# Expert stage: more hidden tiles computed ahead, and a denser interleave of those tiles with the gate-building steps

A Trainium2 kernel in raw Bass, reviewed for correctness before it was run.

## The reference

~~~python
import jax
import jax.numpy as jnp
from jax import lax
import numpy as np
D_MODEL = 1024
BATCH = 1
SEQ = 512
DEPTH = 1
HEAD_DIM = 64
RWKV_WIDTH = D_MODEL // 2
RWKV_HEADS = RWKV_WIDTH // HEAD_DIM
ATTN_WIDTH = D_MODEL - RWKV_WIDTH
ATTN_HEADS = ATTN_WIDTH // HEAD_DIM
MIX_WIDTH = RWKV_WIDTH + ATTN_WIDTH
DECAY_RANK = 64
ICLR_RANK = 64
GATE_RANK = 128
RWKV_SPLITS = (RWKV_WIDTH, 2 * RWKV_WIDTH, 3 * RWKV_WIDTH, 3 * RWKV_WIDTH + DECAY_RANK, 3 * RWKV_WIDTH + DECAY_RANK + ICLR_RANK)
RWKV_COLS = 3 * RWKV_WIDTH + DECAY_RANK + ICLR_RANK + GATE_RANK
IN_COLS = RWKV_COLS + 3 * ATTN_WIDTH
DILATED_PATTERNS = ((128, 1), (512, 4), (2048, 16))
ROPE_THETA = 10000.0
PEER_HEADS = 8
PEER_N_KEYS = 128
PEER_N_EXPERTS = PEER_N_KEYS * PEER_N_KEYS
PEER_QUERY_DIM = 256
PEER_SUBKEY_DIM = PEER_QUERY_DIM // 2
PEER_TOPK = 16
PEER_TOKEN_BLOCK = 128
RMS_EPS = 1e-6
GN_EPS = 64e-5
kernel_name = 'hybrid_rwkv7_dilated_attn_peer'
def rms_norm(x, g):
    xf = x.astype(jnp.float32)
    y = xf * lax.rsqrt(jnp.mean(xf * xf, axis=-1, keepdims=True) + RMS_EPS)
    return (y * g.astype(jnp.float32)).astype(x.dtype)
def rope(x):
    s, dh = x.shape[1], x.shape[-1]
    inv_freq = ROPE_THETA ** (-jnp.arange(0, dh, 2, dtype=jnp.float32) / dh)
    ang = jnp.arange(s, dtype=jnp.float32)[:, None] * inv_freq[None, :]
    cos = jnp.cos(ang)[None, :, None, :]
    sin = jnp.sin(ang)[None, :, None, :]
    xf = x.astype(jnp.float32)
    x1, x2 = xf[..., : dh // 2], xf[..., dh // 2:]
    return jnp.concatenate([x1 * cos - x2 * sin, x1 * sin + x2 * cos], axis=-1).astype(x.dtype)
def rwkv7_time_mix(z, mu, w0, w_up, a0, a_up, g_up, k_k, k_a, r_k, gn_w, gn_b):
    f32 = jnp.float32
    b, s, _ = z.shape
    zf = z.astype(f32)
    z_prev = jnp.pad(zf, ((0, 0), (1, 0), (0, 0)))[:, :-1]
    zm = zf + (z_prev - zf) * mu.astype(f32)
    r, k, v, wd, ad, gd = jnp.split(zm, RWKV_SPLITS, axis=-1)
    w_log = -jax.nn.softplus(-(w0.astype(f32) + jnp.tanh(wd) @ w_up.astype(f32))) - 0.5
    decay = jnp.exp(-jnp.exp(w_log))
    a = jax.nn.sigmoid(a0.astype(f32) + ad @ a_up.astype(f32))
    g = jax.nn.sigmoid(gd) @ g_up.astype(f32)
    def heads(t):
        return t.reshape(b, s, RWKV_HEADS, HEAD_DIM)
    kk = heads(k * k_k.astype(f32))
    kk = kk / jnp.maximum(jnp.sqrt(jnp.sum(kk * kk, axis=-1, keepdims=True)), 1e-12)
    k = k * (1.0 + (a - 1.0) * k_a.astype(f32))
    r_h, k_h, v_h, w_h, a_h = heads(r), heads(k), heads(v), heads(decay), heads(a)
    def step(state, inp):
        r_t, w_t, k_t, v_t, a_t, b_t = inp
        sa = jnp.einsum('bhij,bhj->bhi', state, a_t)
        state = (state * w_t[:, :, None, :] + sa[..., None] * b_t[:, :, None, :]
                 + v_t[..., None] * k_t[:, :, None, :])
        return state, jnp.einsum('bhij,bhj->bhi', state, r_t)
    xs = tuple(jnp.moveaxis(t, 1, 0) for t in (r_h, w_h, k_h, v_h, -kk, kk * a_h))
    state0 = jnp.zeros((b, RWKV_HEADS, HEAD_DIM, HEAD_DIM), f32)
    _, y = lax.scan(step, state0, xs)
    y = jnp.moveaxis(y, 0, 1)
    mean = jnp.mean(y, axis=-1, keepdims=True)
    var = jnp.mean(jnp.square(y - mean), axis=-1, keepdims=True)
    y = ((y - mean) * lax.rsqrt(var + GN_EPS)).reshape(b, s, RWKV_WIDTH) * gn_w.astype(f32) + gn_b.astype(f32)
    bonus = jnp.sum(r_h * k_h * r_k.astype(f32), axis=-1, keepdims=True) * v_h
    return ((y + bonus.reshape(b, s, RWKV_WIDTH)) * g).astype(z.dtype)
def dilated_window_partial(q, k, v, window, dilation):
    f32 = jnp.float32
    b, s, h, dh = q.shape
    n = window // dilation
    span = dilation * n
    sp = -(-s // span) * span
    nb = sp // span
    def to_blocks(t):
        t = jnp.pad(t.astype(f32), ((0, 0), (0, sp - s), (0, 0), (0, 0)))
        t = jnp.moveaxis(t.reshape(b, sp // dilation, dilation, h, dh), 2, 1)
        return t.reshape(b, dilation, nb, n, h, dh)
    def with_prev(t):
        prev = jnp.pad(t, ((0, 0), (0, 0), (1, 0), (0, 0), (0, 0), (0, 0)))[:, :, :-1]
        return jnp.concatenate([prev, t], axis=3)
    qb = to_blocks(q)
    kw = with_prev(to_blocks(k))
    vw = with_prev(to_blocks(v))
    scores = jnp.einsum('brnqhd,brnkhd->brnhqk', qb, kw) * (dh ** -0.5)
    qi = jnp.arange(n)[:, None]
    ki = jnp.arange(2 * n)[None, :]
    dist = n + qi - ki
    band = (dist >= 0) & (dist <= n)
    valid = band[None] & ((jnp.arange(nb)[:, None, None] > 0) | (ki[None] >= n))
    scores = jnp.where(valid[None, None, :, None], scores, -jnp.inf)
    m = jnp.max(scores, axis=-1)
    p = jnp.exp(scores - m[..., None])
    l = jnp.sum(p, axis=-1)
    num = jnp.einsum('brnhqk,brnkhd->brnqhd', p, vw)
    def from_blocks(t):
        rest = t.shape[4:]
        t = jnp.moveaxis(t.reshape(b, dilation, sp // dilation, *rest), 1, 2)
        return t.reshape(b, sp, *rest)[:, :s]
    return from_blocks(num), from_blocks(jnp.moveaxis(m, 3, 4)), from_blocks(jnp.moveaxis(l, 3, 4))
def dilated_mixture_attention(z):
    b, s, _ = z.shape
    q, k, v = jnp.split(z, 3, axis=-1)
    q = rope(q.reshape(b, s, ATTN_HEADS, HEAD_DIM))
    k = rope(k.reshape(b, s, ATTN_HEADS, HEAD_DIM))
    v = v.reshape(b, s, ATTN_HEADS, HEAD_DIM)
    parts = [dilated_window_partial(q, k, v, w, d) for (w, d) in DILATED_PATTERNS]
    m_all = jnp.stack([p[1] for p in parts])
    wts = jnp.exp(m_all - jnp.max(m_all, axis=0))
    num = sum(p[0] * wts[i][..., None] for i, p in enumerate(parts))
    den = sum(p[2] * wts[i] for i, p in enumerate(parts))
    return (num / den[..., None]).reshape(b, s, ATTN_WIDTH).astype(z.dtype)
def peer_ffn(x, w_q, sub_keys, u_tab, v_tab):
    f32 = jnp.float32
    b, s, d = x.shape
    q = jnp.einsum('bsd,dq->bsq', x, w_q).reshape(b, s, PEER_HEADS, 2, PEER_SUBKEY_DIM)
    scores = jnp.einsum('bshcq,ckq->bshck', q.astype(f32), sub_keys.astype(f32))
    top_s, top_i = lax.top_k(scores, PEER_TOPK)
    cand_s = (top_s[..., 0, :, None] + top_s[..., 1, None, :]).reshape(b, s, PEER_HEADS, PEER_TOPK * PEER_TOPK)
    cand_i = (top_i[..., 0, :, None] * PEER_N_KEYS + top_i[..., 1, None, :]).reshape(b, s, PEER_HEADS, PEER_TOPK * PEER_TOPK)
    best_s, pos = lax.top_k(cand_s, PEER_TOPK)
    expert = jnp.take_along_axis(cand_i, pos, axis=-1)
    gate = jax.nn.softmax(best_s, axis=-1).astype(x.dtype)
    t = b * s
    nblk = t // PEER_TOKEN_BLOCK
    xb = x.reshape(nblk, PEER_TOKEN_BLOCK, d)
    eb = expert.reshape(nblk, PEER_TOKEN_BLOCK, PEER_HEADS, PEER_TOPK)
    gb = gate.reshape(nblk, PEER_TOKEN_BLOCK, PEER_HEADS, PEER_TOPK)
    def eval_block(args):
        xc, ec, gc = args
        u = u_tab[ec]
        act = jax.nn.gelu(jnp.einsum('cd,chkd->chk', xc, u), approximate=False)
        return jnp.einsum('chk,chkd->cd', act * gc, v_tab[ec])
    y = lax.map(eval_block, (xb, eb, gb))
    return y.reshape(b, s, d)
def setup_inputs(seed: int = 0) -> dict:
    key = jax.random.key(seed)
    ks = jax.random.split(key, 22)
    L, D = DEPTH, D_MODEL
    f32 = jnp.float32
    def nrm(k, shape, scale):
        return jax.random.normal(k, shape, f32) * scale
    return {
        'x': nrm(ks[0], (BATCH, SEQ, D), 1.0),
        'norm_mix': 1.0 + nrm(ks[1], (L, D), 0.02),
        'w_in': nrm(ks[2], (L, D, IN_COLS), D ** -0.5),
        'rwkv_mu': jax.random.uniform(ks[3], (L, RWKV_COLS), f32),
        'rwkv_w0': jax.random.uniform(ks[4], (L, RWKV_WIDTH), f32, -6.0, -1.0),
        'rwkv_w_up': nrm(ks[5], (L, DECAY_RANK, RWKV_WIDTH), 0.1),
        'rwkv_a0': nrm(ks[6], (L, RWKV_WIDTH), 0.1),
        'rwkv_a_up': nrm(ks[7], (L, ICLR_RANK, RWKV_WIDTH), 0.5 * ICLR_RANK ** -0.5),
        'rwkv_g_up': nrm(ks[8], (L, GATE_RANK, RWKV_WIDTH), GATE_RANK ** -0.5),
        'rwkv_k_k': 0.85 + nrm(ks[9], (L, RWKV_WIDTH), 0.02),
        'rwkv_k_a': 1.0 + nrm(ks[10], (L, RWKV_WIDTH), 0.02),
        'rwkv_r_k': nrm(ks[11], (L, RWKV_HEADS, HEAD_DIM), 0.1),
        'rwkv_gn_w': 1.0 + nrm(ks[12], (L, RWKV_WIDTH), 0.02),
        'rwkv_gn_b': nrm(ks[13], (L, RWKV_WIDTH), 0.02),
        'w_out': nrm(ks[14], (L, MIX_WIDTH, D), MIX_WIDTH ** -0.5),
        'norm_ffn': 1.0 + nrm(ks[15], (L, D), 0.02),
        'peer_w_q': nrm(ks[16], (L, D, PEER_HEADS * PEER_QUERY_DIM), D ** -0.5),
        'peer_sub_keys': nrm(ks[17], (L, 2, PEER_N_KEYS, PEER_SUBKEY_DIM), PEER_SUBKEY_DIM ** -0.5),
        'peer_u': nrm(ks[18], (L, PEER_N_EXPERTS, D), D ** -0.5),
        'peer_v': nrm(ks[19], (L, PEER_N_EXPERTS, D), 0.5),
        'norm_final': 1.0 + nrm(ks[20], (D,), 0.02),
    }
def reference(x, norm_mix, w_in, rwkv_mu, rwkv_w0, rwkv_w_up, rwkv_a0, rwkv_a_up, rwkv_g_up,
              rwkv_k_k, rwkv_k_a, rwkv_r_k, rwkv_gn_w, rwkv_gn_b, w_out, norm_ffn,
              peer_w_q, peer_sub_keys, peer_u, peer_v, norm_final):
    h = x
    for layer in range(DEPTH):
        xn = rms_norm(h, norm_mix[layer])
        z = jnp.einsum('bsd,dc->bsc', xn, w_in[layer])
        y_rwkv = rwkv7_time_mix(z[..., :RWKV_COLS], rwkv_mu[layer], rwkv_w0[layer], rwkv_w_up[layer],
                                rwkv_a0[layer], rwkv_a_up[layer], rwkv_g_up[layer], rwkv_k_k[layer],
                                rwkv_k_a[layer], rwkv_r_k[layer], rwkv_gn_w[layer], rwkv_gn_b[layer])
        y_attn = dilated_mixture_attention(z[..., RWKV_COLS:])
        mixed = jnp.concatenate([y_rwkv, y_attn], axis=-1)
        h = h + jnp.einsum('bsm,md->bsd', mixed, w_out[layer])
        h = h + peer_ffn(rms_norm(h, norm_ffn[layer]), peer_w_q[layer], peer_sub_keys[layer],
                         peer_u[layer], peer_v[layer])
    return rms_norm(h, norm_final)
_drawn_inputs = setup_inputs
def setup_inputs(seed=0):
    import zlib
    import numpy as np
    out = dict(_drawn_inputs(seed))
    spreads = {}
    factors = {}
    for name, (base, spread) in spreads.items():
        noise = np.random.default_rng([zlib.crc32(name.encode()), seed]).standard_normal(out[name].shape)
        drawn = base * np.exp(spread * noise) if base else spread * noise
        out[name] = jnp.asarray(drawn.astype(out[name].dtype))
    for name, factor in factors.items():
        out[name] = (out[name] * factor).astype(out[name].dtype)
    return out
~~~

## The kernel before

This version passed the check below.

Parts that the change does not touch are left out, as marked.

~~~python
from contextlib import ExitStack
import concourse.bass as bass
import concourse.mybir as mybir
import numpy as np
F32 = mybir.dt.float32
F32R = mybir.dt.float32r
U32 = mybir.dt.uint32
ALU = mybir.AluOpType
ACT = mybir.ActivationFunctionType
AX = mybir.AxisListType.X
P = 128
D = 1024
T = 512
KT = D // P
TT = T // P
HD = 64
HP = 4
NHD = 2 * HP
C = 64
NCH = T // C
NRW = 14
NQK = 8
NV = 4
NWIN = NRW + NQK + NV
PH = 8
TOPK = 16
NKEY = 128
NCAND = 64
RAW = 4
RQ = 4
SPL = 3
KAPPA = float(np.exp(-0.5))
RMS_EPS = 1e-6
GN_EPS = 64e-5
LOWEST = -3.0e38
GT = TT - 1
TD = GT * P
SW = 64
NSW = TD // SW
NSEL = PH * TOPK
NEARLY = 34
NMID = 30
NAHEAD = NEARLY + NMID
NLATE = NKEY - NAHEAD
def route_tiles():
    tiles = [("h", 0), ("q", 0), ("q", 1)]
    m = 1
    for h in range(1, PH):
        tiles += [("q", 2 * h), ("q", 2 * h + 1)]
        for _ in range((0, 1, 1, 3, 3, 4, 4, 4)[h]):
            tiles.append(("h", m))
            m += 1
    return tiles + [("h", k) for k in range(m, NEARLY)]
ROUTE_TILES = route_tiles()
def route_source(dram, i):
    kind, m = ROUTE_TILES[i]
    return dram["wq_t"][m] if kind == "q" else dram["u_t"][:, m, :]
CONST_COLS = {}
def build_constants():
    parts = []
    at = 0
    def put(name, a):
        nonlocal at
        a = np.asarray(a, np.float32)
        CONST_COLS[name] = (at, at + a.shape[1])
        at += a.shape[1]
        parts.append(a)
    r = np.arange(P)
    put("ident", np.eye(P))
    put("iota", np.tile(np.arange(P), (P, 1)))
    starts = [0, 16, 24, 32, 40, 44, 48, 52] + list(range(56, 64))
    put("row_starts", np.tile(starts, (P, 1)))
    s, t = r[:, None] % C, np.arange(C)[None, :]
    put("strict", s < t)
    put("inclusive", s <= t)
    for level in range(1, 6):
        m = 1 << level
        put(f"level{level}", (s // (2 * m) == t // (2 * m)) & (s // m % 2 == 0) & (t // m % 2 == 1))
# ... lines 79 to 98 left out
    put("keep", np.tile((np.arange(T) % C != 0), (P, 1)))
    return np.concatenate(parts, axis=1)
build_constants()
NCONST = max(b for _, b in CONST_COLS.values())
NKEEP = CONST_COLS["row_starts"][1]
NSCAN = CONST_COLS["level0_t"][1]
PARAM_COLS = {}
# ... lines 106 to 110 left out
NPARAM = _at
# ... lines 112 to 123 left out
def next_stage(nc, S):
    for s in S.cleared:
        nc.release_semaphore(s)
# ... lines 127 to 141 left out
def project_and_attend(nc, S, dram):
    sem = S.sem
    with ExitStack() as ctx:
        def sb(name, shape, dt=F32):
            return ctx.enter_context(nc.sbuf_tensor(name, shape, dt))
        NS = HP * TT
# ... lines 148 to 172 left out
        K, V, WA = S.zm[:, 4:8, :], S.zm[:, 8:12, :], S.zm[:, 12, :]
# ... lines 174 to 177 left out
        EARLY_Z = list(range(4, 13))
        LATE_Z = [13, 0, 1, 2, 3]
        ORDER = (EARLY_Z + [NRW + NQK + i for i in range(NV)] +
                 [NRW + (i // 2 if i % 2 == 0 else HP + i // 2) for i in range(NQK)] + LATE_Z)
        NFILL = len(LATE_Z)
        UNITS = (8, 4, 2, 3, 2, 2, 3, 2, 2, 3, 2, 2, 3, 2)
        FILLED = [sum(UNITS[:i + 1]) // KT for i in range(len(UNITS))]
        AHEAD = 6
        SUM_AT = 4
# ... lines 187 to 204 left out
        NWARM = 15
# ... lines 206 to 282 left out
        def _(act):
# ... lines 284 to 345 left out
            for i in range(NS + 3):
                if i < NS:
                    exps(i)
                if i >= 2 and i - 2 < NS:
                    take(i - 2)
                if i >= TT + 3 and (i - 3) % TT == 0:
                    pair((i - 3) // TT - 1)
                for f in range(3, NFILL):
                    if i == FILLED.index(f - 2) + 1:
                        high(NF0 + f)
            pair(HP - 1)
        @block.vector
        def _(dve):
# ... lines 359 to 435 left out
            for i in range(NS + 1):
# ... lines 437 to 467 left out
                for f in range(NFILL):
                    if i == FILLED.index(f + 1) + 1:
                        take(NF0 + f)
                    if f >= 3 and i == FILLED.index(f - 2) + 2:
                        low(NF0 + f)
        @block.tensor
        def _(pe):
# ... lines 475 to 552 left out
            for n in range(NF0):
# ... lines 554 to 572 left out
                else:
                    if bank_free(n):
                        pe.wait_ge(s_out, bank_free(n))
                    for k in range(KT):
                        if n == 0 and k == KT // 2:
                            pe.wait_ge(s_lo, 1)
                        if n == 3 and k == 2:
                            square_sum()
                        if n == 0:
# ... lines 582 to 585 left out
            for i in range(NS + 3):
                def fill(count):
                    nonlocal unit
                    for _ in range(count):
# ... lines 590 to 600 left out
                        unit += 1
                share = UNITS[i] if i < len(UNITS) else 0
                if i < NS:
                    scores(i)
                fill(share - share // 2)
                if i >= 2 and i - 2 < NS:
                    turn(i - 2)
                fill(share // 2)
# ... lines 609 to 612 left out
def scaled_half(S, dve, v, st, step, half, signal):
    x = slice(half * T // 2, (half + 1) * T // 2)
    n = slice(half * NCH // 2, (half + 1) * NCH // 2)
    R, K = S.zm[:, 0:4, :], S.zm[:, 4:8, :]
# ... lines 617 to 635 left out
LATE_COUNT = 1 + 1 + (HP + 1) + 2 + 1 + 1
def prepare(nc, S, dram):
    sem = S.sem
    with ExitStack() as ctx:
        def sb(name, shape, dt=F32):
            return ctx.enter_context(nc.sbuf_tensor(name, shape, dt))
# ... lines 642 to 645 left out
        K, WA, G = S.zm[:, 4:8, :], S.zm[:, 12, :], S.zm[:, 13, :]
# ... lines 647 to 742 left out
def scan(nc, S, dram):
    sem = S.sem
    with ExitStack() as ctx:
        def sb(name, shape, dt=F32):
            return ctx.enter_context(nc.sbuf_tensor(name, shape, dt))
        HC = NCH // 2
        HW = C // 2
# ... lines 750 to 762 left out
        LR = 3
# ... lines 764 to 780 left out
        NL = 5
        FULL = HP * C
# ... lines 783 to 806 left out
        def _(pool):
# ... lines 808 to 822 left out
            for ch in range(NCH):
                half, c = divmod(ch, HC)
                if c == 0 and half:
                    pool.wait_ge(s_late, LATE_COUNT)
                    st.do(pool.tensor_tensor(bonus, bonus, S.k_new[:, :, :], ALU.mult), s_rk)
# ... lines 828 to 840 left out
        def _(pe):
            def by_head(out, lhs, rhs, start=True, stop=True):
                for j in range(HP):
                    for h in par:
                        last = nc.tensor.matmul(out[h, j, :], lhs(j, h), rhs(j, h), start=start and (stop or j == 0),
                                                stop=stop and (start or j == HP - 1))
                return last
            def columns(x, ch):
# ... lines 849 to 964 left out
        def _(act):
# ... lines 966 to 976 left out
            def inverses(half):
                for level in range(NL):
                    for c in range(HC):
                        act.wait_ge(s_x, HC * (half * NL + level) + c + 1)
                        st.do(act.activation(xz[:, c, :, 0:HW], cut(level_bank(half, c), 0, C)[:, :, 0:HW], ACT.Copy), s_xc)
                    if half and level == NL - 1:
                        act.wait_ge(S.y_var_ready, 1)
                        st.do(act.activation(S.y_var[:, 0, :], S.y_var[:, 0, :], ACT.Sqrt), S.y_std_ready)
# ... lines 985 to 1004 left out
        def _(dve):
# ... lines 1006 to 1024 left out
            def inverses(half):
# ... lines 1026 to 1032 left out
                for level in range(NL):
                    n = HC * (half * NL + level)
                    m = 2 << level
                    for c in range(HC):
# ... lines 1037 to 1040 left out
                        else:
                            to = tc[:, c].rearrange("p j (b w m) -> p j b w m", w=2, m=m)[:, :, :, 0, :]
                            term = cut(level_bank(half, c), FULL, C)[:, :, 0:HW]
                            st.do(v.tensor_tensor(to, to, term.rearrange("p j (b m) -> p j b m", m=m), ALU.add), s_yadd)
                        if level < NL - 1 and c % 2:
                            chs, cs = pair(c // 2)
                            st.settle()
                            st.do(v.transpose(tt[:, chs].rearrange("p c j t -> p (c j t)"),
                                              tc[:, cs].rearrange("p c j t -> p (c j t)")), s_turned)
                    if half and level < NL - 1:
                        norm_step(S, dve, v, st, level, 0)
                    if not half and level < 2:
                        other_half((4, 2)[level])
                if half:
# ... lines 1055 to 1095 left out
def finish(nc, S, dram):
    sem = S.sem
    KA, KB = range(HP, KT), range(HP)
    EARLY = 6
    with ExitStack() as ctx:
        def sb(name, shape, dt=F32):
            return ctx.enter_context(nc.sbuf_tensor(name, shape, dt))
        M = S.mixed
# ... lines 1104 to 1305 left out
        def _(pe):
# ... lines 1307 to 1366 left out
            for o in range(4, 8):
                for k in KB:
                    from_rwkv(o, k)
                    if o == 7 and k == 1:
                        transposes(2)
                if o < 6:
# ... lines 1373 to 1377 left out
def route(nc, S, dram):
    sem = S.sem
    NM = PH // 2
    TH = 2 * TT
    order = ROUTE_TILES
    SPLIT = 2
    NW = len(order)
    def after_head(h):
        return order.index(("q", 2 * h + 1)) + 1
    with ExitStack() as ctx:
        def sb(name, shape, dt=F32):
            return ctx.enter_context(nc.sbuf_tensor(name, shape, dt))
# ... lines 1390 to 1450 left out
        def _(act):
# ... lines 1452 to 1471 left out
            def store(i):
                kind, m = order[i]
                if kind == "h":
                    act.wait_ge(s_q, i + 1)
                    act.dma_start(dram["hidden"][m], ahead[:, m % 3, :]).then_inc(s_ahead[m % 3], 16)
            for i in range(NW + 2):
                j = i + 1
# ... lines 1479 to 1620 left out
                        for w in range(2):
                            dve.wait_ge(s_mul, 8 * (m - 1) + 4 * (w + 1))
                            add_up(m - 1, w)
                        st.settle()
                    mark(m)
            st.settle()
            dve.wait_ge(s_e, 1)
            st.do(v.tensor_reduce(small[:, :], ex[:, :, :], AX, ALU.add))
            st.settle()
            st.do(v.reciprocal(small[:, :], small[:, :]))
            st.settle()
            st.do(v.tensor_tensor(tab[:, 2, :, :].rearrange("p t (h k) -> p (t h) k", h=PH), ex[:, :, :],
                                  bc(small[:, :], 2, TOPK), ALU.mult), s_keys)
            for w, table in ((1, col_keys[:, :, :]), (0, delta[:, :, :])):
                x = wide[w][:, :, :].rearrange("p (h k) b -> p h k b", k=TOPK)
                st.do(v.tensor_tensor(x, x, bc(table, 2, TOPK), ALU.mult))
                st.settle()
                add_up(NM - 1, w)
            st.settle()
            st.do(v.scalar_tensor_tensor(acc[:, 0, :], tab[:, 0, GT, :], float(NKEY), tab[:, 1, GT, :],
                                         ALU.mult, ALU.add))
            st.settle()
            st.do(v.tensor_copy(S.expert[:, :], acc[:, 0, :]))
            st.do(v.tensor_copy(S.gate_tok[:, :], tab[:, 2, GT, :]))
def experts(nc, S, dram):
    sem = S.sem
    UR, SB = RQ, len(ROUTE_TILES)
    VR = 4
    GR, GN = 2, 4
    HR = 3
    GB = 3
    LAG = TOPK + 8
    BATCH = TOPK
    Q = 8
    R = 3
    NSTEP = TD // Q
    PER = SW // Q
    with ExitStack() as ctx:
        def sb(name, shape, dt=F32):
            return ctx.enter_context(nc.sbuf_tensor(name, shape, dt))
        u_raw = S.wq_raw
        u_hi, u_lo = S.u_hi, S.u_lo
        ahead = S.mixed[:, 0:HR, 0:TD]
        h_sel = sb("hidden_selected", [P, NSEL])
        a_sel = sb("act_selected", [P, NSEL])
        ss = sb("o_ss", [P, 2 * TT])
        minus_row = S.mixed[:, 4, :]
        with ExitStack() as building:
            def sg(name, shape):
                return building.enter_context(nc.sbuf_tensor(name, shape, F32))
            slots = [S.wout_raw[:, i, :].rearrange("p (q k) -> p q k", k=NKEY) for i in range(4)]
            rows = slots[0:R]
            cols = [slots[R], *(sg(f"gated_cols{i}", [P, Q, NKEY]) for i in range(1, R))]
            stage = [sg(f"gate_stage{i}", [P, NKEY, SW]) for i in range(2)]
        v_raw = S.wout_raw
        u_sel = sb("u_selected", [P, GB, D])
        final_sq = u_sel[:, 0, :]
        act_g = sb("hidden", [P, 2, TD])
        a_hi = sb("a_hi", [P, 2, TD], F32R)
        a_lo = sb("a_lo", [P, 2, TD], F32R)
        gates = sb("gates", [P, GR, NSW, GN, SW])
        products = sb("dot_products", [P, 2, D], mybir.dt.bfloat16)
        v_hi = sb("v_hi", [P, 2, D], F32R)
        v_lo = sb("v_lo", [P, 2, D], F32R)
        v_sel = sb("v_selected", [P, GB, D])
        s_u = S.wq_in
        s_v = [sem(f"e_v{i}") for i in range(VR)]
        s_g = [sem(f"e_g{i}") for i in range(GR)]
        s_store = [sem(f"e_store{i}") for i in range(HR)]
        s_back = [sem(f"e_back{i}") for i in range(HR)]
        s_uhi, s_ulo, s_h, s_gelu, s_gated, s_ahi, s_alo = (sem("e_uhi"), sem("e_ulo"), sem("e_h"), sem("e_gelu"),
                                                            sem("e_gated"), sem("e_ahi"), sem("e_alo"))
        s_vhi, s_vlo, s_o, s_acc = sem("e_vhi"), sem("e_vlo"), sem("e_o"), sem("e_acc")
        s_ss, s_norm, s_root, s_sc, s_out = sem("e_ss"), sem("e_norm"), sem("e_root"), sem("e_sc"), sem("e_out")
        s_last = sem("e_last")
        s_usel = [sem(f"e_usel{i}") for i in range(GB)]
        s_vsel = [sem(f"e_vsel{i}") for i in range(GB)]
        s_dot, s_act, s_mul, s_sum = sem("e_dot"), sem("e_act"), sem("e_mul"), sem("e_sum")
        s_cols, s_rows, s_rows_act, s_dist = sem("w_cols"), sem("w_rows"), sem("w_rows_act"), sem("w_dist")
        s_minus, s_used, s_taken = sem("w_minus"), sem("w_used"), sem("w_taken")
        s_written = [sem(f"w_written{i}") for i in range(2)]
        block = ctx.enter_context(nc.Block())
        u_rows = dram["u_rows"]
        v_rows = dram["v"].rearrange("i j d -> (i j) d")
        tab = S.tab
        NH = NMID + NLATE
        def tile_of(n):
            return NAHEAD + n if n < NLATE else n - NLATE
        def out_bank(t, d):
            return 2 + 2 * t + d
        def steps_before(n):
            if n <= NLATE:
                return n * 5 // 3
            return min(NLATE * 5 // 3 + (n - NLATE) * 3 // 4, NSEL + LAG)
        def low_done(m):
            return s_ulo, m - 1
        def by_act(r):
            return r % 2 == 1
        def route_stored(eng):
            for r in range(3):
                eng.wait_ge(S.route_stored[r], 16 * len(range(r, NEARLY, 3)))
        def written(eng, e):
            eng.wait_ge(s_written[e], 16 * (NSW // 2))
        @block.sync
        def _(sp):
            def load_u(m):
                if m >= UR and m < NH:
                    if m - UR >= 2:
                        sp.wait_ge(*low_done(m - UR))
                    sp.dma_start(u_raw[:, (SB + m) % UR, :], dram["u_t"][:, NEARLY + m, :]).then_inc(
                        s_u[(SB + m) % UR], 16)
            def load_v(n):
                if n >= VR:
                    sp.wait_ge(s_vlo, n - VR + 1)
                sp.dma_start(v_raw[:, n % VR, :], dram["v"][:, tile_of(n), :]).then_inc(s_v[n % VR], 16)
            def load_gates(g):
                if g >= GR:
                    sp.wait_ge(s_gated, GN * (g - GR + 1))
                j = tile_of(GN * g)
                sp.dma_start(gates[:, g % GR, :, :, :], dram["gates_in"][:, :, j:j + GN, :]).then_inc(s_g[g % GR], 16)
            def load_hidden(n):
                m = n - NLATE
                if m >= HR:
                    sp.wait_ge(s_gated, n - HR + 1)
                sp.dma_start(ahead[:, m % HR, :], dram["hidden"][m]).then_inc(s_back[m % HR], 16)
            for r in range(NSTEP):
                if r % 2 == 1:
                    load_u(r // 2 + UR)
            sp.wait_ge(s_used, NSTEP)
            for m in range(NSTEP // 2 + UR, NMID + UR):
                load_u(m)
                if m == NMID:
                    for n in range(VR - 1):
                        load_v(n)
            for e in range(2):
                written(sp, e)
            load_gates(0)
            route_stored(sp)
            for k in range(HR):
                sp.wait_ge(s_store[k], 16 * len(range(k, NMID, HR)))
            for n in range(NKEY):
                if n % GN == 0 and n + GN < NKEY and n < NLATE - 2:
                    load_gates(n // GN + 1)
                load_u(NMID + UR + n)
                if NLATE <= n + 2 < NKEY:
                    load_hidden(n + 2)
                if n + VR - 1 < NKEY:
                    load_v(n + VR - 1)
                if n % GN == 0 and n + GN < NKEY and n >= NLATE - 2:
                    load_gates(n // GN + 1)
            for i, t in enumerate((GT, *range(GT))):
                for d in range(2):
                    w = slice(d * T, (d + 1) * T)
                    sp.wait_ge(s_sc, 2 * i + d + 1)
                    sp.dma_start(dram["out"][t * P:(t + 1) * P, w], S.h[:, t, w]).then_inc(s_out, 16)
            sp.wait_ge(s_out, 32 * TT)
        @block.gpsimd
        def _(pool):
            for s in range(NSW):
                pool.wait_ge(s_taken, PER * (s + 1))
                pool.dma_start(dram["gates"][s], stage[s % 2][:, :, :]).then_inc(s_written[s % 2], 16)
            pool.wait_ge(s_used, NSTEP)
            written(pool, 0)
            for i in range(NSEL + LAG):
                if i < NSEL:
                    if i >= GB:
# ... lines 1787 to 1800 left out
        def _(act):
            def split_u(m):
                if m < NH:
                    act.wait_ge(s_u[(SB + m) % UR], 16 * ((SB + m) // UR + 1))
                    act.wait_ge(s_h, m - 1)
                    act.activation(u_hi[:, m % 2, :], u_raw[:, (SB + m) % UR, :], ACT.Copy).then_inc(s_uhi, 1)
            def mark_rows(r):
                if r >= R:
# ... lines 1809 to 1815 left out
            def take_gates(r):
                s = r // PER
                if s >= 2 and r % PER == 0:
                    act.wait_ge(s_written[s % 2], 16 * (s // 2))
                if r == 0:
                    route_stored(act)
                act.wait_ge(s_used, r + 1)
                at = r % PER * Q
                act.activation(stage[s % 2][:, :, at:at + Q],
                               S.ps[:, 2 + 2 * (r % R):4 + 2 * (r % R), :].rearrange("p b (t j) -> p j (b t)", j=NKEY),
                               ACT.Copy).then_inc(s_taken, 1)
            def run_ahead(m):
                act.wait_ge(s_h, m + 1)
                if m >= HR:
                    act.wait_ge(s_store[m % HR], 16 * (m // HR))
                act.activation(ahead[:, m % HR, :], S.ps[:, m % 2, 0:TD], ACT.Gelu).then_inc(s_gelu, 1)
            def store(m):
                act.wait_ge(s_gelu, m + 1)
                act.dma_start(dram["hidden"][NEARLY + m], ahead[:, m % HR, :]).then_inc(s_store[m % HR], 16)
            def selected(b):
                act.wait_ge(s_dot, BATCH * (b + 1))
                x = slice(b * BATCH, (b + 1) * BATCH)
                act.activation(a_sel[:, x], h_sel[:, x], ACT.Gelu).then_inc(s_act, 1)
            def square(t, d):
                act.activation(final_sq[:, d * T:(d + 1) * T], S.h[:, t, d * T:(d + 1) * T], ACT.Square,
                               scale=D ** -0.5, accum_out=ss[:, 2 * t + d:2 * t + d + 1]).then_inc(s_ss, 1)
            def root(i, t):
                act.wait_ge(s_norm, i + 1)
                act.activation(ss[:, 2 * t:2 * t + 1], ss[:, 2 * t:2 * t + 1], ACT.Sqrt).then_inc(s_root, 1)
            act.wait_ge(s_minus, 1)
            mark_rows(1)
            run_ahead(0)
            split_u(2)
            store(0)
            for r in range(NSTEP):
                take_gates(r)
                if by_act(r + 2) and r + 2 < NSTEP:
                    mark_rows(r + 2)
                if r % 2 == 1:
                    m = r // 2 + 1
                    run_ahead(m)
                    split_u(m + 2)
                    store(m)
            for m in range(NSTEP // 2 + 1, NMID):
                run_ahead(m)
                split_u(m + 2)
                store(m)
            dots = 0
            for n in range(NKEY):
                if n < NLATE:
                    act.wait_ge(s_h, NMID + n + 1)
                    if n == 0:
                        written(act, 0)
                    if n >= 2:
                        act.wait_ge(s_alo, n - 1)
                    act.activation(act_g[:, n % 2, :], S.ps[:, (NMID + n) % 2, 0:TD], ACT.Gelu).then_inc(s_gelu, 1)
                    split_u(NMID + n + 2)
                act.wait_ge(s_v[n % VR], 16 * (n // VR + 1))
                if n == 0:
                    written(act, 1)
                if n >= 2:
                    act.wait_ge(s_o, n - 1)
                act.activation(v_hi[:, n % 2, :], v_raw[:, n % VR, :], ACT.Copy).then_inc(s_vhi, 1)
                act.wait_ge(s_gated, n + 1)
                act.activation(a_hi[:, n % 2, :], act_g[:, n % 2, :], ACT.Copy).then_inc(s_ahi, 1)
                while dots < NSEL // BATCH and steps_before(n + 1) >= BATCH * (dots + 1) + 2:
                    selected(dots)
                    dots += 1
            act.wait_ge(s_sum, NSEL)
            for d in range(2):
                square(GT, d)
            root(0, GT)
            for t in range(GT):
                for d in range(2):
                    act.wait_ge(s_acc, 2 * t + d + 1)
                    act.wait_ge(s_ss, 2 * t + d + 1)
                    square(t, d)
                if t == 0:
                    root(1, 0)
            root(2, 1)
            root(3, 2)
        @block.vector
        def _(dve):
            v = nc.vector
            def split_u(m):
                if m < NH:
                    dve.wait_ge(s_uhi, m - 1)
                    dve.wait_ge(s_h, m - 1)
                    v.tensor_tensor(u_lo[:, m % 2, :], u_raw[:, (SB + m) % UR, :], u_hi[:, m % 2, :].bitcast(F32),
                                    ALU.subtract).then_inc(s_ulo, 1)
            def one_hot(r):
                if r >= R:
                    dve.wait_ge(s_used, r - R + 1)
                for q in range(Q):
                    tok = r * Q + q
                    v.tensor_scalar(cols[r % R][:, q, :], S.const("iota"), tab[:, 1, tok:tok + 1],
                                    tab[:, 2, tok:tok + 1], ALU.is_equal, ALU.mult).then_inc(s_cols, 1)
                if not by_act(r):
                    v.tensor_tensor(rows[r % R][:, :, :], bc(S.const("iota"), 1, Q),
                                    bc(tab[:, 0, r * Q:(r + 1) * Q], 2, NKEY), ALU.is_equal).then_inc(s_rows, 1)
            def dot(i):
                dve.wait_ge(s_usel[i % GB], 16 * (i // GB + 1))
                if i >= 2:
                    dve.wait_ge(s_dot, i - 1)
                v.tensor_tensor_reduce(products[:, i % 2, :], u_sel[:, i % GB, :], S.xn_tok[:, :], 1.0, 0.0, ALU.mult,
                                       ALU.add, h_sel[:, i:i + 1]).then_inc(s_dot, 1)
            def combine(k):
                b = k // BATCH
                if k % BATCH == 0:
                    x = slice(b * BATCH, (b + 1) * BATCH)
                    dve.wait_ge(s_act, b + 1)
                    v.tensor_tensor(a_sel[:, x], a_sel[:, x], S.gate_tok[:, x], ALU.mult).then_inc(s_mul, 1)
                    dve.wait_ge(s_mul, b + 1)
                dve.wait_ge(s_vsel[k % GB], 16 * (k // GB + 1))
                if k:
                    dve.wait_ge(s_sum, k)
                v.scalar_tensor_tensor(S.h[:, GT, :], v_sel[:, k % GB, :], a_sel[:, k:k + 1], S.h[:, GT, :], ALU.mult,
                                       ALU.add).then_inc(s_sum, 1)
            v.tensor_scalar(minus_row[:, 0:TD], tab[:, 0, 0:TD], -1.0, None, ALU.mult).then_inc(s_minus, 1)
            for r in range(NSTEP):
                one_hot(r)
                if r % 2 == 0 and r >= 2:
                    split_u(r // 2 + 1)
            for m in range(NSTEP // 2 + 1, NMID + 1):
                split_u(m)
            written(dve, 0)
            for n in range(NKEY):
                p = n % 2
                if n < NLATE:
                    split_u(NMID + n + 1)
                some = range(steps_before(n), steps_before(n + 1))
                for i in some:
                    if i < NSEL:
                        dot(i)
                if n < NLATE:
                    dve.wait_ge(s_gelu, NMID + n + 1)
                    hidden = act_g[:, p, :]
                else:
                    m = n - NLATE
                    dve.wait_ge(s_alo, n - 1)
                    dve.wait_ge(s_back[m % HR], 16 * (m // HR + 1))
                    hidden = ahead[:, m % HR, :]
                g = n // GN
                dve.wait_ge(s_g[g % GR], 16 * (g // GR + 1))
                v.tensor_tensor(act_g[:, p, :].rearrange("p (s t) -> p s t", t=SW),
                                hidden.rearrange("p (s t) -> p s t", t=SW), gates[:, g % GR, :, n % GN, :],
                                ALU.mult).then_inc(s_gated, 1)
                dve.wait_ge(s_vhi, n + 1)
                v.tensor_tensor(v_lo[:, p, :], v_raw[:, n % VR, :], v_hi[:, p, :].bitcast(F32),
                                ALU.subtract).then_inc(s_vlo, 1)
                dve.wait_ge(s_ahi, n + 1)
                v.tensor_tensor(a_lo[:, p, :], act_g[:, p, :], a_hi[:, p, :].bitcast(F32),
                                ALU.subtract).then_inc(s_alo, 1)
                for i in some:
                    if i >= LAG:
                        combine(i - LAG)
            st = Steps(dve, S.own_dve, S.counts)
            def mean(i, t):
                r = ss[:, 2 * t:2 * t + 1]
                dve.wait_ge(s_ss, 2 * i + 2)
# ... lines 1976 to 2002 left out
        def _(pe):
            def hidden(m):
                if m >= 2:
                    pe.wait_ge(*low_done(m))
# ... lines 2007 to 2009 left out
                    last = three_pass(nc, S.ps[:, m % 2, 0:TD], u_hi[:, m % 2, w], u_lo[:, m % 2, w],
                                      S.xn_hi[:, k, 0:TD], S.xn_lo[:, k, 0:TD], k == 0, k == KT - 1)
                last.then_inc(s_h, 1)
            def place(r):
                if by_act(r):
                    pe.wait_ge(s_rows_act, r // 2 + 1)
                else:
                    pe.wait_ge(s_rows, r // 2 + 1)
                if r >= R:
                    pe.wait_ge(s_taken, r - R + 1)
                for q in range(Q):
                    pe.wait_ge(s_cols, Q * r + q + 1)
                    b, at = divmod(q * P, T)
                    last = nc.tensor.matmul(S.ps[:, 2 + 2 * (r % R) + b, at:at + P], rows[r % R][:, q, :],
                                            cols[r % R][:, q, :], start=True, stop=True)
                last.then_inc(s_used, 1)
            def outputs(n, tokens=range(GT)):
                if tokens[0] == 0:
                    pe.wait_ge(s_vlo, n + 1)
                    pe.wait_ge(s_alo, n + 1)
                if n == 0:
                    pe.wait_ge(s_taken, NSTEP)
                p = n % 2
                for t in tokens:
                    x = slice(t * P, (t + 1) * P)
                    for d in range(2):
                        w = slice(d * T, (d + 1) * T)
                        last = three_pass(nc, S.ps[:, out_bank(t, d), :], a_hi[:, p, x], a_lo[:, p, x],
                                          v_hi[:, p, w], v_lo[:, p, w], n == 0, n == NKEY - 1)
                        if n == NKEY - 1:
                            last.then_inc(s_last, 1)
                if n < NKEY - 1 and tokens[-1] == GT - 1:
                    last.then_inc(s_o, 1)
            hidden(0)
            for r in range(NSTEP):
                place(r)
                if r % 2 == 1:
                    hidden(r // 2 + 1)
            for m in range(NSTEP // 2 + 1, NMID):
                hidden(m)
            for n in range(NKEY):
                if n < NLATE:
                    hidden(NMID + n)
                if 0 < n < NKEY - 1:
                    outputs(n - 1)
            outputs(NKEY - 2, range(0, GT - 1))
            outputs(NKEY - 1, range(0, 1))
            outputs(NKEY - 2, range(GT - 1, GT))
            outputs(NKEY - 1, range(1, GT))
def build(nc, dram):
    with ExitStack() as ctx:
        def sb(name, shape, dt=F32):
            return ctx.enter_context(nc.sbuf_tensor(name, shape, dt))
        S = Shared()
        S.counts = {}
        S.stage, S.cleared = [], []
        def stage_sem(name):
            S.stage.append(nc.alloc_semaphore(name=name))
            return S.stage[-1]
        S.sem = lambda name: ctx.enter_context(nc.semaphore(name))
        S.wq_in = [S.sem(f"q_raw{i}") for i in range(RQ)]
        S.y_var_ready, S.y_std_ready, S.y_normed, S.y_taken = (S.sem("n_var"), S.sem("n_std"), S.sem("n_y"),
                                                               S.sem("n_taken"))
        S.wout_in = [S.sem(f"m_raw{i}") for i in range(HP)]
        S.route_stored = [S.sem(f"q_ahead{i}") for i in range(3)]
        S.own_dve, S.own_act, S.own_pool = S.sem("own_dve"), S.sem("own_act"), S.sem("own_pool")
        S.sem = stage_sem
        S.ps = ctx.enter_context(nc.psum_tensor("ps", [P, 8, 512], F32))
        S.consts_late = sb("consts_late", [P, NKEEP])
        S.params = sb("params", [P, NPARAM])
        S.g_final = sb("g_final", [P, D])
        def const(name):
            a, b = CONST_COLS[name]
            if b <= NKEEP:
                return S.consts_late[:, a:b]
# ... lines 2085 to 2088 left out
        with ExitStack() as front:
            def sf(name, shape, dt=F32):
                return front.enter_context(nc.sbuf_tensor(name, shape, dt))
# ... lines 2092 to 2095 left out
            with ExitStack() as until_finish:
                S.zm = until_finish.enter_context(nc.sbuf_tensor("z_mixed", [P, NRW, T], F32))
                S.gate = until_finish.enter_context(nc.sbuf_tensor("gate", [P, HP, T], F32))
# ... lines 2099 to 2104 left out
            with ExitStack() as rwkv:
                def sr(name, shape, dt=F32):
                    return rwkv.enter_context(nc.sbuf_tensor(name, shape, dt))
                with ExitStack() as until_scan:
                    S.consts = until_scan.enter_context(nc.sbuf_tensor("consts", [P, NCONST - NSCAN], F32))
                    S.up = until_scan.enter_context(nc.sbuf_tensor("up_weights", [P, 3, T], F32))
# ... lines 2111 to 2113 left out
                with ExitStack() as attn:
                    S.qk = attn.enter_context(nc.sbuf_tensor("qk", [P, NQK, T], F32))
                    S.v_tok = attn.enter_context(nc.sbuf_tensor("v_tok", [P, TT, T], F32))
                    project_and_attend(nc, S, dram)
                    next_stage(nc, S)
                with ExitStack() as chunks:
                    def sc(name, shape, dt=F32):
                        return chunks.enter_context(nc.sbuf_tensor(name, shape, dt))
# ... lines 2122 to 2136 left out
                with ExitStack() as attention_half:
                    S.wa_hi = attention_half.enter_context(nc.sbuf_tensor("wout_a_hi", [P, HP, D], F32R))
                    S.wa_lo = attention_half.enter_context(nc.sbuf_tensor("wout_a_lo", [P, HP, D], F32R))
# ... lines 2140 to 2150 left out
def kernel(**inputs):
# ... lines 2152 to 2186 left out
    dram = {k: nc.dram_tensor(f"in_{k}", v.shape, mybir.dt.from_np(v.dtype), kind="ExternalInput").ap()
            for k, v in arrays.items()}
    dram["out"] = nc.dram_tensor("out_h", (T, D), F32, kind="ExternalOutput").ap()
    gates = nc.dram_tensor("gate_matrix", (NSW, P, NKEY, SW), F32, kind="Internal").ap()
    dram["gates"] = gates
    dram["gates_in"] = gates.rearrange("s p j t -> p s j t")
    dram["hidden"] = nc.dram_tensor("hidden_ahead", (NAHEAD, P, TD), F32, kind="Internal").ap()
# ... lines 2194 to 2197 left out
~~~

## The change

The expert stage computes some hidden tiles while the gate matrix is being built and parks them in DRAM, so the main loop over 128 key tiles has less matmul work. This version raises that middle group from 30 to 38 tiles. It places 30 of them beside the 48 gate steps, five in every eight, instead of 24 at one every second step. A shared table, `WITH_TILE`, with the helper `tile_after`, gives PE, ACT and DVE the same schedule, and SP issues the matching weight loads.

~~~diff
--- before.py
+++ after.py
@@ -38,9 +38,9 @@
 SW = 64
 NSW = TD // SW
 NSEL = PH * TOPK
 NEARLY = 34
-NMID = 30
+NMID = 38
 NAHEAD = NEARLY + NMID
 NLATE = NKEY - NAHEAD
 def route_tiles():
     tiles = [("h", 0), ("q", 0), ("q", 1)]
@@ -1653,8 +1653,10 @@
     BATCH = TOPK
     Q = 8
     R = 3
     NSTEP = TD // Q
+    WITH_TILE = [r for r in range(NSTEP) if r % 8 in (1, 2, 4, 5, 7)]
+    NWITH = len(WITH_TILE)
     PER = SW // Q
     with ExitStack() as ctx:
         def sb(name, shape, dt=F32):
             return ctx.enter_context(nc.sbuf_tensor(name, shape, dt))
@@ -1715,8 +1717,10 @@
         def low_done(m):
             return s_ulo, m - 1
         def by_act(r):
             return r % 2 == 1
+        def tile_after(r):
+            return WITH_TILE.index(r) + 1 if r in WITH_TILE else 0
         def route_stored(eng):
             for r in range(3):
                 eng.wait_ge(S.route_stored[r], 16 * len(range(r, NEARLY, 3)))
         def written(eng, e):
@@ -1742,13 +1746,12 @@
                 m = n - NLATE
                 if m >= HR:
                     sp.wait_ge(s_gated, n - HR + 1)
                 sp.dma_start(ahead[:, m % HR, :], dram["hidden"][m]).then_inc(s_back[m % HR], 16)
-            for r in range(NSTEP):
-                if r % 2 == 1:
-                    load_u(r // 2 + UR)
+            for m in range(UR, NWITH + UR):
+                load_u(m)
             sp.wait_ge(s_used, NSTEP)
-            for m in range(NSTEP // 2 + UR, NMID + UR):
+            for m in range(NWITH + UR, NMID + UR):
                 load_u(m)
                 if m == NMID:
                     for n in range(VR - 1):
                         load_v(n)
@@ -1850,14 +1853,14 @@
             for r in range(NSTEP):
                 take_gates(r)
                 if by_act(r + 2) and r + 2 < NSTEP:
                     mark_rows(r + 2)
-                if r % 2 == 1:
-                    m = r // 2 + 1
+                m = tile_after(r)
+                if m:
                     run_ahead(m)
                     split_u(m + 2)
                     store(m)
-            for m in range(NSTEP // 2 + 1, NMID):
+            for m in range(NWITH + 1, NMID):
                 run_ahead(m)
                 split_u(m + 2)
                 store(m)
             dots = 0
@@ -1933,11 +1936,11 @@
                                        ALU.add).then_inc(s_sum, 1)
             v.tensor_scalar(minus_row[:, 0:TD], tab[:, 0, 0:TD], -1.0, None, ALU.mult).then_inc(s_minus, 1)
             for r in range(NSTEP):
                 one_hot(r)
-                if r % 2 == 0 and r >= 2:
-                    split_u(r // 2 + 1)
-            for m in range(NSTEP // 2 + 1, NMID + 1):
+                if tile_after(r) >= 2:
+                    split_u(tile_after(r))
+            for m in range(NWITH + 1, NMID + 1):
                 split_u(m)
             written(dve, 0)
             for n in range(NKEY):
                 p = n % 2
@@ -2042,11 +2045,11 @@
                     last.then_inc(s_o, 1)
             hidden(0)
             for r in range(NSTEP):
                 place(r)
-                if r % 2 == 1:
-                    hidden(r // 2 + 1)
-            for m in range(NSTEP // 2 + 1, NMID):
+                if tile_after(r):
+                    hidden(tile_after(r))
+            for m in range(NWITH + 1, NMID):
                 hidden(m)
             for n in range(NKEY):
                 if n < NLATE:
                     hidden(NMID + n)
~~~

## The check

The check is the build for the chip, then a run in the instruction-level simulator with its race detector on. The run must end, and the outputs must be finite and agree with the reference within bounds. The ways it can end:

A. it passes
B. a data race: two accesses to the same memory (SBUF, PSUM or DRAM) that nothing orders, a PSUM bank conflict among them
C. a semaphore race: a wait that different increments can meet, or an increment or clear that is not ordered with a wait and can change what the wait sees
D. deadlock or hang: instructions wait on each other for ever, whether the build finds the cycle, the simulator stops, or the run times out
E. NaN or inf turns up in an output or on the way
F. wrong values: finite, but they differ from the reference by more than the check allows
G. a read of memory that was never written or still holds another tile's data, or an access out of bounds
H. the build refuses the kernel: no space, an operand or instruction that the hardware rules do not allow, or a check of the builder such as low-precision accumulation
I. the chip stops the program with an error

## The review, before the run

**Constants.** `NMID` = 38 gives `NAHEAD` = 72 and `NLATE` = 56, and `NH` stays 94. `NSTEP` is 48, so `WITH_TILE` holds 6 × 5 = 30 steps and `tile_after` runs from 1 (r = 1) to 30 (r = 47). 56 and 72 are multiples of `GN` = 4, so each gate group still reads four adjacent tiles.

**Tile sequence per engine.** All sequences are gapless.
- PE runs `hidden(0)`, then 1..30, then 31..37, then `hidden(NMID + n)`.
- ACT splits 2, then 3..32, then 33..39, then 40 + n.
- DVE splits 2..30, 31..38, then 39 + n. Hence `low_done(m)` as `s_ulo >= m-1` still means split m.
- SP loads 4..33, then 34..41, then 42 + n. `m == NMID` (38) falls in the second range, so the first `load_v` calls are issued, after `s_used` reaches 48.

**Cycles in the gate loop.** DVE's split of tile M needs ACT's split M and `hidden(M-2)`, both placed at the step of tile M-2. That step is at least three earlier. `place(r)` needs `one_hot(r)`, the rows marked by ACT at r-2, and `take_gates(r-3)`, all earlier. `load_u(33)` needs split 29, made at r = 45, before SP's wait on `s_used`. No cycle found.

**Buffers.**
- `u_raw` slots wait for the low split four tiles back, so at most one load per slot semaphore is in flight.
- `u_hi` and `u_lo` wait for `s_h >= m-1`.
- `ahead` slots wait on `s_store`. SP's final counts follow `NMID` (13, 13 and 12 stores), so reading the parked tiles back is ordered after the stores.
- `hidden_ahead` is sized by `NAHEAD`. No SBUF shape depends on the changed constants.
- `s_gelu` waits use `NMID + n + 1`, which matches 38 ahead activations plus the late ones.

**Selected-expert schedule.** This code is not edited but depends on `NLATE`, and it deserves the least trust. DVE spreads `NSEL + LAG` = 128 + 24 = 152 slots over the main loop with `some = range(steps_before(n), steps_before(n + 1))`. Slot i runs `dot(i)` for i < 128 and `combine(i - LAG)` for i >= 24. All 128 combines happen only if `steps_before(128)` is 152. The function returns `min(NLATE * 5 // 3 + (n - NLATE) * 3 // 4, NSEL + LAG)`.

- Before: 64·5//3 = 106, plus 64·3//4 = 48, is 154. The `min` clips it to 152.
- After: 56·5//3 = 93, plus 72·3//4 = 54, is 147. The `min` does not bind.

The last slot is therefore 146, and the last call is `combine(122)`. Each combine increments `s_sum` once, so it stops at 123. All 128 dots still run, and ACT's last `selected` needs 130 slots, which is met. The missing work is combines 123..127.

After its loop ACT executes `act.wait_ge(s_sum, NSEL)`, which asks for 128. It can never pass. ACT then never squares or makes the `s_ss` increments. DVE's `mean` waits on `s_ss`, and SP's output stores wait on `s_sc`. If Pool recycles the three `v_sel` slots on `s_sum`, its last gathers stall too. The visible DVE code goes directly from the loop to `st = Steps(...)`, with no remainder loop. A tail hidden in the omitted lines is unlikely, because the old schedule reached 152 and needed none.

**Other classes.** Short counts would give wrong values only if nobody waited for the full count, but ACT does. The changed code adds no unordered access and leaves operand shapes alone. Numerics are unchanged.

Chances: A 4%, B 2%, C 1%, D 90%, E 0.5%, F 1%, G 0.5%, H 0.5%, I 0.5%.

Forecast: D

## The result

The version deadlocked.

~~~text
DeadlockException: Deadlock detected!
simulate(): machine quiescent with 23 timeline(s) still parked — deadlock:
  core 0 I-11099: parked on DeviceAcquire { device: Engine { engine: Activation, component: WAIT_STAGE }, role: OTHER, parts: DeviceParts { mask: 65535, mode: 0 } }
  core 0 I-11099: parked on SemWait { wait: SyncWait { sync_type: semaphore, id: 158, ant_name: Some("e_sum"), wait_mode: sem_ge_imm, wait_value: Some(128), wait_reg: None }, receive_overhead_ns: 8 }
  core 0 I-11100: parked on DeviceAcquire { device: Engine { engine: Activation, component: WAIT_STAGE }, role: OTHER, parts: DeviceParts { mask: 65535, mode: 0 } }
  core 0 I-11102: parked on DeviceAcquire { device: Engine { engine: Activation, component: WAIT_STAGE }, role: OTHER, parts: DeviceParts { mask: 65535, mode: 0 } }
  core 0 I-11104: parked on DeviceAcquire { device: Engine { engine: Activation, component: WAIT_STAGE }, role: OTHER, parts: DeviceParts { mask: 65535, mode: 0 } }
  core 0 I-13603: parked on SemWait { wait: SyncWait { sync_type: semaphore, id: 143, ant_name: Some("e_ss"), wait_mode: sem_ge_imm, wait_value: Some(2), wait_reg: None }, receive_overhead_ns: 7 }
  core 0 I-13605: parked on DeviceAcquire { device: Engine { engine: DVE, component: WAIT_STAGE }, role: OTHER, parts: DeviceParts { mask: 65535, mode: 0 } }
  core 0 I-13607: parked on DeviceAcquire { device: Engine { engine: DVE, component: WAIT_STAGE }, role: OTHER, parts: DeviceParts { mask: 65535, mode: 0 } }
  core 0 I-13608: parked on DeviceAcquire { device: Engine { engine: DVE, component: WAIT_STAGE }, role: OTHER, parts: DeviceParts { mask: 65535, mode: 0 } }
  core 0 I-13610: parked on DeviceAcquire { device: Engine { engine: DVE, component: WAIT_STAGE }, role: OTHER, parts: DeviceParts { mask: 65535, mode: 0 } }
  core 0 I-13612: parked on DeviceAcquire { device: Engine { engine: DVE, component: WAIT_STAGE }, role: OTHER, parts: DeviceParts { mask: 65535, mode: 0 } }
  core 0 I-13614: parked on DeviceAcquire { device: Engine { engine: DVE, component: WAIT_STAGE }, role: OTHER, parts: DeviceParts { mask: 65535, mode: 0 } }
  core 0 I-13616: parked on DeviceAcquire { device: Engine { engine: DVE, component: WAIT_STAGE }, role: OTHER, parts: DeviceParts { mask: 65535, mode: 0 } }
  core 0 I-13618: parked on DeviceAcquire { device: Engine { engine: DVE, component: WAIT_STAGE }, role: OTHER, parts: DeviceParts { mask: 65535, mode: 0 } }
  core 0 I-13626: parked on DeviceAcquire { device: Engine { engine: DVE, component: ISSUE_Q
~~~

## The repair

A later version passed the same check. Against the failing version:

~~~diff
--- before.py
+++ after.py
@@ -1706,20 +1706,20 @@
         v_rows = dram["v"].rearrange("i j d -> (i j) d")
         tab = S.tab
         NH = NMID + NLATE
         def tile_of(n):
             return NAHEAD + n if n < NLATE else n - NLATE
         def out_bank(t, d):
             return 2 + 2 * t + d
         def steps_before(n):
             if n <= NLATE:
-                return n * 5 // 3
-            return min(NLATE * 5 // 3 + (n - NLATE) * 3 // 4, NSEL + LAG)
+                return n * 7 // 4
+            return min(NLATE * 7 // 4 + (n - NLATE) * 3 // 4, NSEL + LAG)
         def low_done(m):
             return s_ulo, m - 1
         def by_act(r):
             return r % 2 == 1
         def tile_after(r):
             return WITH_TILE.index(r) + 1 if r in WITH_TILE else 0
         def route_stored(eng):
             for r in range(3):
                 eng.wait_ge(S.route_stored[r], 16 * len(range(r, NEARLY, 3)))
~~~

## Why

**The fault.** `NMID = 38` makes `NLATE = NKEY - NAHEAD` fall from 64 to 56. The change left this function as it was:

`return min(NLATE * 5 // 3 + (n - NLATE) * 3 // 4, NSEL + LAG)`

The function also times the selected-expert work on DVE. Slot i runs `dot(i)` while i < `NSEL` = 128, and `combine(i - LAG)` once i >= `LAG` = 24. All 128 combines need `NSEL + LAG` = 152 slots, so `steps_before(128)` must be 152.

- Before the change: 64·5//3 = 106, plus 64·3//4 = 48, gives 154. The `min` clips it to 152.
- After it: 56·5//3 = 93, plus 72·3//4 = 54, gives 147. The `min` caps from above only, so it does not make up the shortage.

The old margin was two slots. Late trips get 5/3 of a slot and the others 3/4, so eight trips moved from the first kind to the second cost seven.

**How the message comes about.** DVE's loop over n ends with slot 146, which is `combine(122)`. Each combine does one `.then_inc(s_sum, 1)`, so `s_sum` stops at 123.

ACT finishes its own loop over n and reaches `act.wait_ge(s_sum, NSEL)`. This is the parked wait on `e_sum` with value 128. Its calls to `square`, which increment `s_ss`, come after that wait.

DVE goes on after its loop to `mean`, whose `dve.wait_ge(s_ss, 2 * i + 2)` has the value 2 at i = 0. This is the parked wait on `e_ss`. The squares it needs are behind ACT's wait.

DVE and ACT are therefore both stopped, but the root is a missing producer rather than two waits in the wrong order. The combines come before `mean` in DVE's code and none is left. Among the lines printed, nothing else increments `s_sum`. The first `WAIT_STAGE` line is for I-11099, the instruction that also holds the `e_sum` wait; the other `WAIT_STAGE` lines have later ids on the same two engines, which fits instructions queued behind these two waits.

**The repair.** Both returns change from `5 // 3` to `7 // 4`. Now 56·7//4 = 98, plus 54, is 152. The last slot is 151, so `combine(127)` runs and `s_sum` reaches 128.

Both lines change together, so the schedule has no jump at n = `NLATE`. The first sets the rate within the late trips, and the second starts from the value reached at n = `NLATE`. Changing only the second would also make `steps_before(128)` 152, but would add the five missing slots in one jump between n = 56 and n = 57; this is the arithmetic only, and does not show that such a schedule ends (not run).

This is a cure. The wait for 128 stays, and the five missing combines are executed. Lowering the wait to 123 would have left columns 123 to 127 of the selected experts out of `S.h[:, GT, :]` (not run).

The repaired version keeps `NMID = 38`, `WITH_TILE`, `tile_after` and every reordered loop on SP, ACT, DVE and PE. It passed, so the new interleave has nothing to do with the fault. The repaired total meets 152 with no slack, so a further cut of `NLATE` under the same rates can fall short again.

**What is not settled.** The tool's listing is cut off, so it does not show whether Pool's gathers are among the 23 parked timelines. The waits inside Pool's gather loop are left out as well. The final value 123 of `s_sum` comes from the arithmetic; the tool prints only the value waited for.

## On a chip

The fault would hang a chip too, because `act.wait_ge(s_sum, NSEL)` asks for five increments that no printed instruction makes, so the output stores that depend on it would never be issued and the run would time out. This rests on the code and on the Trainium skill's "Debugging Trainium Hangs", which names unsatisfiable semaphore waits as a usual cause of kernel hangs. It was not run on a chip.

## The review in hindsight

The review named the cause and the letter. The deciding step was to follow `NLATE` out of the edited lines into `steps_before` and put both sets of numbers in: "After: 56·5//3 = 93, plus 72·3//4 = 54, is 147. The `min` does not bind." It then turned 147 slots into `combine(122)` and 123 increments, and set that against ACT's wait for 128.

It also asked why this would be a hang and not wrong values, and answered that ACT waits for the full count. The tool's two waits, `e_sum` at 128 and `e_ss` at 2, are the ones it described, though it did not state the value 2. Its remark on Pool was put as a condition, which fits the omitted lines. Its closing of the new interleave as free of cycles agrees with the repaired version, which keeps that interleave and passes.

## What to carry to other kernels

When a change alters a loop bound or a tile count, search for every other use of that constant, and recompute any hand-tuned rate that spreads a fixed amount of work over the loop. Evaluate the schedule at its last trip and compare it with the total that some later wait demands. A `min` against the total guards against overshooting only; it says nothing about reaching the total.
